# Splitting the expert search on the vector engine: side top-16s after the first dot group, pair search inside the second

A Trainium2 kernel in raw Bass, reviewed for correctness before it was run.

## The reference

~~~python
import jax, jax.numpy as jnp
from jax import lax
import numpy as np
D_MODEL = 1024
BATCH = 1
SEQ = 256
DEPTH = 2
N_A_LAYERS = DEPTH // 2
N_B_LAYERS = DEPTH - N_A_LAYERS
CONV_WIDTH = 3
SB_HEADS = 16
SB_HEAD_DIM = D_MODEL // SB_HEADS
Q_BLOCK = 128
PEER_HEADS = 8
PEER_N_KEYS = 128
PEER_N_EXPERTS = PEER_N_KEYS * PEER_N_KEYS
PEER_KEY_DIM = 128
PEER_QUERY_DIM = 2 * PEER_KEY_DIM
PEER_TOPK = 16
TOKEN_CHUNK = 128
RMS_EPS = 1e-6
kernel_name = "yoco_shortconv_stickbreaking_peer"
def rmsnorm(x, g):
    xf = x.astype(jnp.float32)
    y = xf * lax.rsqrt(jnp.mean(xf * xf, axis=-1, keepdims=True) + RMS_EPS)
    return (y * g.astype(jnp.float32)).astype(x.dtype)
def short_conv_mixer(xn, w_in, conv_k, w_out):
    L = xn.shape[1]
    b_gate, c_gate, h = jnp.split(xn @ w_in, 3, axis=-1)
    u = c_gate * h
    up = jnp.pad(u, ((0, 0), (CONV_WIDTH - 1, 0), (0, 0)))
    conv = up[:, 0:L] * conv_k[0]
    for i in range(1, CONV_WIDTH):
        conv = conv + up[:, i:i + L] * conv_k[i]
    return (b_gate * conv) @ w_out
def stick_breaking_attention(q, k, v):
    B, S, H, Dh = q.shape
    nb = S // Q_BLOCK
    scale = Dh ** -0.5
    q_blocks = q.reshape(B, nb, Q_BLOCK, H, Dh).transpose(1, 0, 3, 2, 4)
    k_pos = jnp.arange(S)
    def one_block(args):
        q_blk, blk = args
        z = jnp.einsum('bhqd,bhkd->bhqk', q_blk, k).astype(jnp.float32) * scale
        q_pos = blk * Q_BLOCK + jnp.arange(Q_BLOCK)
        causal = k_pos[None, :] < q_pos[:, None]
        log_not = jnp.where(causal, jax.nn.log_sigmoid(-z), 0.0)
        after = lax.cumsum(log_not, axis=3, reverse=True) - log_not
        w = jnp.where(causal, jnp.exp(jax.nn.log_sigmoid(z) + after), 0.0)
        return jnp.einsum('bhqk,bhkd->bhqd', w.astype(v.dtype), v)
    out = lax.map(one_block, (q_blocks, jnp.arange(nb)))
    return out.transpose(1, 0, 3, 2, 4).reshape(B, S, H * Dh)
def peer_ffn(xn, w_query, subkeys, u_tbl, v_tbl):
    B, S, D = xn.shape
    tok = xn.reshape(-1, TOKEN_CHUNK, D)
    def one_chunk(xc):
        C = xc.shape[0]
        q = (xc @ w_query).reshape(C, PEER_HEADS, 2, PEER_KEY_DIM)
        s = jnp.einsum('chpd,hpnd->chpn', q, subkeys).astype(jnp.float32)
        s1, i1 = lax.top_k(s[:, :, 0], PEER_TOPK)
        s2, i2 = lax.top_k(s[:, :, 1], PEER_TOPK)
        cand = (s1[..., :, None] + s2[..., None, :]).reshape(C, PEER_HEADS, PEER_TOPK * PEER_TOPK)
        top_s, top_c = lax.top_k(cand, PEER_TOPK)
        idx = (jnp.take_along_axis(i1, top_c // PEER_TOPK, axis=-1) * PEER_N_KEYS
               + jnp.take_along_axis(i2, top_c % PEER_TOPK, axis=-1))
        gate = jax.nn.softmax(top_s, axis=-1)
        act = jax.nn.gelu(jnp.einsum('chkd,cd->chk', u_tbl[idx], xc).astype(jnp.float32), approximate=False)
        coef = (gate * act).astype(xc.dtype)
        return jnp.einsum('chk,chkd->cd', coef, v_tbl[idx])
    return lax.map(one_chunk, tok).reshape(B, S, D)
def setup_inputs(seed: int = 0) -> dict:
    key = jax.random.key(seed)
    ks = jax.random.split(key, 16)
    D = D_MODEL
    f32 = jnp.float32
    nrm = lambda k, shape, s: jax.random.normal(k, shape, f32) * s
    return {
        "x": nrm(ks[0], (BATCH, SEQ, D), 1.0),
        "norm_mix": 1.0 + nrm(ks[1], (DEPTH, D), 0.02),
        "norm_ffn": 1.0 + nrm(ks[2], (DEPTH, D), 0.02),
        "conv_w_in": nrm(ks[3], (N_A_LAYERS, D, 3 * D), D ** -0.5),
        "conv_kernel": nrm(ks[4], (N_A_LAYERS, CONV_WIDTH, D), CONV_WIDTH ** -0.5),
        "conv_w_out": nrm(ks[5], (N_A_LAYERS, D, D), D ** -0.5),
        "norm_kv": 1.0 + nrm(ks[6], (D,), 0.02),
        "w_kv": nrm(ks[7], (D, 2 * SB_HEADS * SB_HEAD_DIM), D ** -0.5),
        "attn_w_q": nrm(ks[8], (N_B_LAYERS, D, SB_HEADS * SB_HEAD_DIM), D ** -0.5),
        "attn_w_o": nrm(ks[9], (N_B_LAYERS, SB_HEADS * SB_HEAD_DIM, D), D ** -0.5),
        "peer_w_query": nrm(ks[10], (DEPTH, D, PEER_HEADS * PEER_QUERY_DIM), D ** -0.5),
        "peer_subkeys": nrm(ks[11], (DEPTH, PEER_HEADS, 2, PEER_N_KEYS, PEER_KEY_DIM), PEER_KEY_DIM ** -0.5),
        "peer_u": nrm(ks[12], (DEPTH, PEER_N_EXPERTS, D), D ** -0.5),
        "peer_v": nrm(ks[13], (DEPTH, PEER_N_EXPERTS, D), PEER_HEADS ** -0.5),
        "norm_final": 1.0 + nrm(ks[14], (D,), 0.02),
    }
def reference(x, norm_mix, norm_ffn, conv_w_in, conv_kernel, conv_w_out, norm_kv, w_kv,
              attn_w_q, attn_w_o, peer_w_query, peer_subkeys, peer_u, peer_v, norm_final):
    B, S, D = x.shape
    h = x
    k_shared = None
    v_shared = None
    for layer in range(DEPTH):
        xn = rmsnorm(h, norm_mix[layer])
        if layer < N_A_LAYERS:
            h = h + short_conv_mixer(xn, conv_w_in[layer], conv_kernel[layer], conv_w_out[layer])
        else:
            j = layer - N_A_LAYERS
            q = (xn @ attn_w_q[j]).reshape(B, S, SB_HEADS, SB_HEAD_DIM)
            h = h + stick_breaking_attention(q, k_shared, v_shared) @ attn_w_o[j]
        h = h + peer_ffn(rmsnorm(h, norm_ffn[layer]), peer_w_query[layer], peer_subkeys[layer],
                         peer_u[layer], peer_v[layer])
        if layer == N_A_LAYERS - 1:
            k_flat, v_flat = jnp.split(rmsnorm(h, norm_kv) @ w_kv, 2, axis=-1)
            k_shared = k_flat.reshape(B, S, SB_HEADS, SB_HEAD_DIM).transpose(0, 2, 1, 3)
            v_shared = v_flat.reshape(B, S, SB_HEADS, SB_HEAD_DIM).transpose(0, 2, 1, 3)
    return rmsnorm(h, norm_final)
_drawn_inputs = setup_inputs
def setup_inputs(seed=0):
    import zlib
    import numpy as np
    out = dict(_drawn_inputs(seed))
    spreads = {}
    factors = {'norm_kv': 3.89, 'norm_final': 2.877}
    for name, (base, spread) in spreads.items():
        noise = np.random.default_rng([zlib.crc32(name.encode()), seed]).standard_normal(out[name].shape)
        drawn = base * np.exp(spread * noise) if base else spread * noise
        out[name] = __import__('jax').numpy.asarray(drawn.astype(out[name].dtype))
    for name, factor in factors.items():
        out[name] = (out[name] * factor).astype(out[name].dtype)
    return out
~~~

## The kernel before

This version passed the check below.

Parts that the change does not touch are left out, as marked.

~~~python
from contextlib import ExitStack
import concourse.bass as bass
from concourse import mybir
F32 = mybir.dt.float32
U32 = mybir.dt.uint32
ALU = mybir.AluOpType
ACT = mybir.ActivationFunctionType
AX_X = mybir.AxisListType.X
P = 128
EPS = 1e-6
FOUND = -3.0e38
MASKED = -1.0e4
COLS = 256
W_RING = 3
W_KEPT = 4
U_SLOTS = 8
V_SLOTS = 8
GROUP = 8
def trunk(nc, x, norm_mix, norm_ffn, conv_w_in, conv_kernel, conv_w_out, norm_kv, w_kv,
          attn_w_q, attn_w_o, peer_w_query, peer_subkeys, peer_u, peer_v, norm_final, out):
    _, T, D = x.shape
    LAYERS, HEADS, _, KEYS, KD = peer_subkeys.shape
    EXPERTS = peer_u.shape[1]
    TAPS = conv_kernel.shape[1]
    CH = T // P
    KT = D // P
    TOPK = 16
    DH = 64
    PAIRS = D // (2 * DH)
    NH = CH * HEADS
    STEPS = LAYERS * NH
    GROUPS = TOPK // GROUP
    assert (CH, KEYS, KD, COLS) == (2, P, P, 2 * P) and GROUPS == 2 and D == PAIRS * P and KT == PAIRS
    W_EARLY = (U_SLOTS + V_SLOTS) // 2
    assert U_SLOTS == GROUP and V_SLOTS == GROUP and TAPS == 3 and LAYERS == 2
    NB = D // COLS
    BY_DVE = GROUP // 2
    SLOTS = HEADS * GROUPS
# ... lines 39 to 50 left out
    PARTS = ((2, "act"), (1, "dve"), (0, "dve"))
    BOTH = 1
# ... lines 53 to 58 left out
    FIRST = 3
# ... lines 60 to 70 left out
    QUERIED = {1: [(0, 2)], 2: [(1, hd) for hd in range(FIRST)]}
# ... lines 72 to 92 left out
    PROJECTED = {1: [("key", 0), ("qry", 0), ("val", 0)], 2: [("z", 0), ("key", 1), ("qry", 1)],
# ... lines 94 to 97 left out
    GAINS = [(9, 0), (13, 1)]
# ... lines 99 to 133 left out
    for j in range(NB):
        for part, _ in PARTS:
            stream(conv_w_in[0], part * D + j * COLS, FILL["conv", "both" if j < BOTH else 1, j, part], "conv", j, part)
        if j == 1:
            stream(peer_subkeys[0], None, FILL["subkeys", 0, 3], "subkeys", 0)
    for q in range(NB):
        stream(conv_w_out[0], q * COLS, ("half", q // 2), "out0", q)
    for hd in range(HEADS):
        stream(peer_w_query[0], hd * COLS, FILL["query", 0, "both" if hd >= FIRST else 1, hd], "query", 0, hd)
    for c in range(CH):
        for t in sorted(PROJECTED):
            for name, j in PROJECTED[t]:
                if name in ("key", "qry", "val"):
                    w, first = {"key": (w_kv, 0), "qry": (attn_w_q[0], 0), "val": (w_kv, D)}[name]
                    stream(w, first + j * COLS, FILL[name, c, j], name, c, j)
            if t == 6 and c == 0:
                stream(peer_subkeys[1], None, FILL["subkeys", 1, 3], "subkeys", 1)
        for q in range(NB if c == 0 else 0):
            stream(attn_w_o[0], q * COLS, FILL["out", 1, q], "out", q)
        for hd in range(HEADS):
            stream(peer_w_query[1], hd * COLS, FILL["query", 1, c, hd], "query", 1 + c, hd)
    KEPT = W_RING + W_EARLY
    EARLY_SLOTS = [0, 1, 2, 3, 4, 5, 6, 7, 8, 9, 10, 1, 2, 11, 12, 13, 14, 15]
    assert len(EARLY_SLOTS) == BLOCK["query", 0, 0] + 1 and W_RING == 3 and KEPT == 11
    w_slot, ringed = list(EARLY_SLOTS), 0
    for m in range(len(EARLY_SLOTS), len(blocks)):
        kept = m - BLOCK["out", 0]
        w_slot.append(KEPT + kept if 0 <= kept < W_KEPT else ringed % W_RING)
        ringed += not 0 <= kept < W_KEPT
    def before_in_slot(m):
        earlier = [b for b in range(m) if w_slot[b] == w_slot[m]]
        return (earlier[-1] if earlier else None), len(earlier)
    NORM_ORDER = [("mix0", 0), ("mix0", 1), ("ffn0", 0), ("ffn0", 1), ("kv", 0), ("ffn1", 0), ("kv", 1), ("ffn1", 1),
                  ("final", 0), ("final", 1)]
    with ExitStack() as ctx:
        def sb(name, shape, dt=F32):
            return ctx.enter_context(nc.sbuf_tensor(name, shape, dt))
        def sem(name):
            return ctx.enter_context(nc.semaphore(name))
# ... lines 173 to 207 left out
        coef = [sb(f"coef{b}", [P, TOPK]) for b in range(2)]
        diag = sb("diag", [P, GROUP, P])
        keyT = sb("keyT", [P, KT, T])
        value = sb("value", [P, CH, D])
# ... lines 212 to 236 left out
        sums = ctx.enter_context(nc.psum_tensor("sums", [P, 4, 512], F32))
        banks = ctx.enter_context(nc.psum_tensor("banks", [P, 4, 512], F32))
# ... lines 239 to 298 left out
        def _(sp):
# ... lines 300 to 306 left out
            for m, (w, col) in enumerate(blocks):
                before, _ = before_in_slot(m)
                if before is not None:
                    wait_freed(sp, before)
                at = w_place[w_slot[m]]
                if col is None:
                    sp.dma_start(at.rearrange("p k n -> p (k n)").rearrange("p (k n) -> p k n", n=KD),
                                 w.rearrange("h s n d -> n (h s) d")).then_inc(w_landed[w_slot[m]], 16)
                else:
                    sp.dma_start(at, w.rearrange("(k p) n -> p k n", p=P)[:, :, col:col + COLS]).then_inc(w_landed[w_slot[m]], 16)
            for c in range(CH):
                sp.wait_ge(normed, normed_count("final", c))
# ... lines 319 to 321 left out
        def _(pool):
# ... lines 323 to 343 left out
            def gather_pair(i):
                for b in range(2):
# ... lines 346 to 348 left out
                    for g in range(GROUPS):
                        for j in range(GROUP):
                            if not (isinstance(n, int) and n == 0 and g == 0):
                                pool.wait_ge(dot_done, GROUP * (GROUPS * n + g - 1) + j + 1)
                                pool.sem_inc(slot_clear, 1)
                            elif j % 2 == 0:
                                early_weights_used(j)
                            k = g * GROUP + j
                            pool.indirect_dma_start(
                                u_row[j], None, u_table,
                                bass.IndirectOffsetOnAxis(ap=expert[b][:, k:k + 1], axis=0)).then_inc(u_landed[j], 16)
                        for j in range(GROUP):
                            k = g * GROUP + j
                            if isinstance(n, int) and n == 0 and g == 0:
                                if k % 2 == 0:
# ... lines 364 to 367 left out
                            pool.indirect_dma_start(
                                v_row[j], None, v_table,
                                bass.IndirectOffsetOnAxis(ap=expert[b][:, k:k + 1], axis=0)).then_inc(v_landed[j], 16)
            gather_pair(0)
# ... lines 372 to 374 left out
        def _(pe):
# ... lines 376 to 415 left out
            def score(layer, c, hd):
                wait_read(pe, "query", layer, c, hd)
                bank = take("score", layer, c, hd)
                for at in range(CH if c == "both" else 1):
                    for p in range(2):
                        last = nc.tensor.matmul(bank[:, (2 * at + p) * P:(2 * at + p + 1) * P],
                                                queryT[:, hd % 2, p, at * P:(at + 1) * P], subT[:, 2 * hd + p, :],
                                                start=True, stop=True)
                last.then_inc(bank_done, 1)
            def combine(n, b, g, end=TOPK):
                if g == 0 and not (isinstance(n, int) and n < 2):
                    pe.wait_ge(head_added, n - 1)
                for k in range(g * GROUP, min(end, (g + 1) * GROUP)):
                    pe.wait_ge(diag_ready, TOPK * n + k + 1)
                    pe.wait_ge(v_landed[k % V_SLOTS], 16 * (GROUPS * n + g + 1))
                    for half in range(2):
                        last = nc.tensor.matmul(sums[:, 2 * b + half, :], diag[:, k % GROUP, :],
                                                v_row[k % V_SLOTS][:, half * 512:(half + 1) * 512],
                                                start=(k == 0), stop=(k == end - 1))
# ... lines 435 to 455 left out
            def logits(c, j):
                for e in range(2):
                    bank, r = take("z", c, j, e), slice(e * DH, (e + 1) * DH)
                    for blk in range(1 - c, 2):
                        kc = c - 1 + blk
                        for q in range(2):
                            at, hp = 2 * blk + q, 2 * j + q
                            last = nc.tensor.matmul(bank[:, at * P:(at + 1) * P], keyT[r, hp, kc * P:(kc + 1) * P],
                                                    qryT[c][r, hp, :], start=(at == 2 - 2 * c), stop=True,
                                                    skip_group_check=True)
                    last.then_inc(bank_done, 1)
# ... lines 467 to 571 left out
            for c in range(CH):
                for t in range(SLOTS):
                    n = HEADS * (1 + c) + t // GROUPS
                    combine(n, n % 2, t % GROUPS)
                    mixer_slot(c, t)
            first = (STEPS - HEADS) // 2
            combine(2 * first, 0, 0)
            for hd in (6, 7, 8):
                if hd < HEADS:
                    query(1, 1, hd)
                score(1, 1, hd - 1)
            combine(2 * first, 0, 1)
            for g in range(GROUPS):
                combine(2 * first + 1, 1, g)
            with pe.Fori(first + 1, STEPS // 2 - 1) as i:
                combine_pair(i)
            for g in range(GROUPS):
# ... lines 589 to 593 left out
        def _(act):
# ... lines 595 to 635 left out
            def gates(n, b):
                act.wait_ge(top_ready, n + 1)
                nc.scalar.activation(gate[b][:], top[b][:], ACT.Exp, bias=negmax[:, b:b + 1],
                                     accum_out=gate_sum[:, b:b + 1]).then_inc(gate_done, 1)
            def weigh(n, b, g, part=None):
                js = range(GROUP) if part is None else range(part * GROUP // 2, (part + 1) * GROUP // 2)
                ks = slice(g * GROUP + js.start, g * GROUP + js.stop)
                act.wait_ge(dot_done, TOPK * n + ks.stop)
                nc.scalar.activation(gelu[b][:, ks], dots[b][:, ks], ACT.Gelu).then_inc(gelu_done, 1)
# ... lines 645 to 647 left out
                for j in js:
                    k = g * GROUP + j
                    if not (isinstance(n, int) and n == 0 and g == 0):
                        act.wait_ge(v_used, TOPK * n + k - GROUP + 1)
                    nc.scalar.activation(diag[:, j, :], ident[:], ACT.Copy, scale=coef[b][:, k:k + 1]).then_inc(diag_ready, 1)
            def weigh_pair(i, last=False):
                for b in range(2):
                    n = 2 * i + b
                    weigh(n, b, 0)
                    if not (last and b == 1):
                        gates(n + 1, 1 - b)
                    if last and b == 1:
# ... lines 660 to 697 left out
                             scale=1.0 if name == "key" else float(DH) ** -0.5)
                if t == 7 and c == 0:
                    turned_subkeys(1)
                if (t, c) in GAINS:
                    act.wait_ge(normed, normed_count(*(("ffn0", 1), ("ffn1", 1))[c]))
                    for half in range(2):
                        read(("gain", c, half), gain[:, half * 512:(half + 1) * 512])
                if t == 12:
                    turned_norm("ffn1", c, kvT)
                    queries(1, c, 0)
                for hd in {13: [1], 14: [2, 3], 15: [4, 5]}.get(t, []):
                    queries(1, c, hd)
                    scored(1, c, hd - 1)
            nc.scalar.preload_act_table_set("natural_log_exp_and_others")
            for c in range(CH):
                norm_sums("mix0", c)
            act.wait_ge(consts, 10)
            read(("vectors",), vecs[:, :], lambda bank: bank[:, 0:48])
            def conv_group(c, j):
                at = slice(0, T) if c == "both" else slice(c * P, (c + 1) * P)
                n = at.stop - at.start
                read(("conv", c, j, 2), conv_h[:, j % 2, :, at],
                     lambda bank: bank[:, 0:2 * n].rearrange("p (s t) -> p s t", s=2))
            for j in range(NB):
                if j >= 2:
                    wait_read(act, "conv", "both" if j - 2 < BOTH else 0, j - 2, 1)
                conv_group("both" if j < BOTH else 0, j)
            norm_sums("ffn0", 0)
            conv_group(1, BOTH)
            turned_subkeys(0)
            turned_norm("ffn0", 0, xT[:, :, 0:P])
            queries(0, 0, 0)
            scored(0, 0, 0)
            for j in range(BOTH + 1, NB):
                if j >= BOTH + 2:
                    wait_read(act, "conv", 1, j - 2, 1)
                conv_group(1, j)
                if j == BOTH + 1:
                    gates(0, 0)
            weigh(0, 0, 0)
            queries(0, 0, 1)
            scored(0, 0, 1)
            for n in range(4):
                for g in range(GROUPS):
                    t = GROUPS * n + g
                    if t > 0:
                        weigh(n, n % 2, g)
                    if g == 0:
                        gates(n + 1, 1 - n % 2)
                    if t == 1:
                        nc.scalar.preload_act_table_set("natural_log_exp_and_others")
                        norm_sums("ffn0", 1)
                    if t == 2:
                        turned_norm("ffn0", 1, xT[:, :, P:T])
                    for c, hd in QUERIED.get(t, []):
                        queries(0, c, hd)
                        scored(0, c, hd)
            with act.Fori(2, HEADS // 2) as i:
                weigh_pair(i)
            for c in range(CH):
                for t in range(SLOTS):
                    n = HEADS * (1 + c) + t // GROUPS
                    weigh(n, n % 2, t % GROUPS)
                    if t == SLOTS - 1 or (t % GROUPS == 0 and t < SLOTS - GROUPS):
                        gates(n + 1, 1 - n % 2)
                    mixer_slot(c, t)
            first = (STEPS - HEADS) // 2
            weigh(2 * first, 0, 0)
            gates(2 * first + 1, 1)
            nc.scalar.preload_act_table_set("natural_log_exp_and_others")
            norm_sums("final", 0)
            for hd in (6, 7, 8):
                if hd < HEADS:
                    queries(1, 1, hd)
                scored(1, 1, hd - 1)
            weigh(2 * first, 0, 1)
            weigh(2 * first + 1, 1, 0)
            gates(2 * first + 2, 0)
            weigh(2 * first + 1, 1, 1)
            with act.Fori(first + 1, STEPS // 2 - 1) as i:
                weigh_pair(i)
            weigh_pair(STEPS // 2 - 1, last=True)
            nc.scalar.preload_act_table_set("natural_log_exp_and_others")
            norm_sums("final", 1)
        @block.vector
        def _(dve):
            done = [0]
            def mark(ins):
                ins.then_inc(dve_step, 1)
                done[0] = done[0] + 1
                return done[0]
            def need(value):
                dve.wait_ge(dve_step, value)
            def need_apart(value):
                need(value)
                if not isinstance(value, int):
                    dve.sem_inc(search_clear, 1)
            def norm_stream(norm, c):
                mean, y, r, t = (stat[:, q, c:c + 1] for q in (1, 3, 4, 5))
                dve.wait_ge(squares, normed_count(norm, c))
                nc.vector.tensor_scalar(mean, stat[:, 0, c:c + 1], 1.0 / D, EPS, ALU.mult, ALU.add).then_inc(means, 1)
                dve.wait_ge(estimates, normed_count(norm, c))
                need(mark(nc.vector.tensor_tensor(t, y, y, ALU.mult)))
                need(mark(nc.vector.tensor_tensor(t, t, mean, ALU.mult)))
                need(mark(nc.vector.tensor_scalar(t, t, -0.5, 1.5, ALU.mult, ALU.add)))
                need(mark(nc.vector.tensor_tensor(r, y, t, ALU.mult)))
                if norm in ("mix0", "kv"):
                    nc.vector.tensor_scalar(xn[:, c, :], h[:, c, :], r, None, ALU.mult).then_inc(normed, 1)
                else:
                    if norm == "ffn0":
                        dve.wait_ge(gain_loaded, 16)
                    else:
                        wait_read(dve, "gain", norm == "final", 1)
                    nc.vector.scalar_tensor_tensor(out=xn[:, c, :], in0=h[:, c, :], scalar=r, in1=gain[:],
                                                   op0=ALU.mult, op1=ALU.mult).then_inc(normed, 1)
            def turned_norm(norm, c, outs):
                for half in range(2):
                    wait_filled(dve, "turn", norm, c, half)
                    for t, (dst, col) in enumerate(outs):
                        g = vecs[:, col + 4 * half:col + 4 * half + 4].unsqueeze(2).to_broadcast([P, 4, P])
                        ins = nc.vector.tensor_tensor(dst[:, 4 * half:4 * half + 4, :],
                                                      bank_of("turn", norm, c, half).rearrange("p (k t) -> p k t", t=P), g, ALU.mult)
                    ins.then_inc(bank_read["dve"], 1)
            def add_mixer(c):
                for half in range(2):
                    dve.wait_ge(out_done, 2 * c + half + 1)
                    at = h[:, c, half * 512:(half + 1) * 512]
                    nc.vector.tensor_tensor(at, sums[:, 2 * c + half, :], at, ALU.add).then_inc(out_added, 1)
            def top16(values, indices, src, scratch, start):
                need_apart(start)
                a = mark(nc.vector.max(values[:, 0:8], src))
                need_apart(a)
                r = mark(nc.vector.match_replace(scratch, values[:, 0:8], src, FOUND))
                mark(nc.vector.max_index(indices[:, 0:8], values[:, 0:8], src))
                need_apart(r)
                b = mark(nc.vector.max(values[:, 8:16], scratch))
                need_apart(b)
                return mark(nc.vector.max_index(indices[:, 8:16], values[:, 8:16], scratch))
            def find_experts(n, at, b, layer):
                s = mark(nc.vector.tensor_copy(srch, scores[:, bass.ds(at, 1), :].rearrange("p a k -> p (a k)")))
                for p in range(2):
                    e = top16(side_v[:, p, :], side_i[:, p, :], srch[:, p * KEYS:(p + 1) * KEYS],
                              srch2[:, p * KEYS:(p + 1) * KEYS], s)
                need(e)
                c = mark(nc.vector.tensor_tensor(cand.rearrange("p (a b) -> p a b", b=TOPK),
                                                 side_v[:, 0, :].unsqueeze(2).to_broadcast([P, TOPK, TOPK]),
                                                 side_v[:, 1, :].unsqueeze(1).to_broadcast([P, TOPK, TOPK]), ALU.add))
                e = top16(top[b][:], cand_i[:], cand, cand2, c)
                need(e)
                nc.vector.tensor_scalar(negmax[:, b:b + 1], top[b][:, 0:1], -1.0, None, ALU.mult).then_inc(top_ready, 1)
                mark(nc.vector.tensor_scalar(digit[:, 0, :], cand_i[:], 4, None, ALU.logical_shift_right))
                d = mark(nc.vector.tensor_scalar(digit[:, 1, :], cand_i[:], TOPK - 1, None, ALU.bitwise_and))
                need(d)
                d = mark(nc.vector.tensor_tensor(pick.rearrange("p a k j -> p (a k) j"),
                                                 digit[:].rearrange("p a k -> p (a k)").unsqueeze(2).to_broadcast([P, 2 * TOPK, TOPK]),
                                                 iota[:].unsqueeze(1).to_broadcast([P, 2 * TOPK, TOPK]), ALU.is_equal))
                need(d)
                d = mark(nc.vector.tensor_tensor(pick, pick,
                                                 side_i[:].unsqueeze(2).to_broadcast([P, 2, TOPK, TOPK]), ALU.mult))
                need(d)
                d = mark(nc.vector.tensor_reduce(picked[:].rearrange("p a k -> p (a k)"),
                                                 pick.rearrange("p a k j -> p (a k) j"), AX_X, ALU.add))
                need(d)
                d = mark(nc.vector.scalar_tensor_tensor(out=expert_f[:], in0=picked[:, 0, :], scalar=float(KEYS),
                                                        in1=picked[:, 1, :], op0=ALU.mult, op1=ALU.add))
                need(d)
                nc.vector.tensor_scalar(expert[b][:], expert_f[:], float(layer * EXPERTS), None, ALU.add).then_inc(expert_ready, 1)
            def dot_group(n, chunk, b, g, js=range(GROUP)):
                for j in js:
                    k = g * GROUP + j
                    dve.wait_ge(u_landed[j], 16 * (GROUPS * n + g + 1))
                    nc.vector.scalar_tensor_tensor(out=u_row[j], in0=u_row[j], scalar=1.0,
                                                   in1=xn[:, bass.ds(chunk, 1), :].rearrange("p c d -> p (c d)"),
                                                   op0=ALU.mult, op1=ALU.mult,
                                                   accum_out=dots[b][:, k:k + 1]).then_inc(dot_done, 1)
            def add_head(n, chunk, b, rows=TOPK):
                dve.wait_ge(v_used, TOPK * n + rows)
                at = h[:, bass.ds(chunk, 1), :].rearrange("p c d -> p (c d)")
                nc.vector.tensor_tensor(at, sums[:, 2 * b:2 * b + 2, :].rearrange("p a d -> p (a d)"), at,
                                        ALU.add).then_inc(head_added, 1)
            def coefficients(n, b, g, part=None):
                dve.wait_ge(gelu_done, GROUPS * n + g + 1 + (part or 0))
                if g == 0:
                    dve.wait_ge(gate_done, n + 1)
                    need(mark(nc.vector.reciprocal(gate_inv[:, b:b + 1], gate_sum[:, b:b + 1])))
                js = range(GROUP) if part is None else range(part * GROUP // 2, (part + 1) * GROUP // 2)
                ks = slice(g * GROUP + js.start, g * GROUP + js.stop)
                nc.vector.scalar_tensor_tensor(out=coef[b][:, ks], in0=gelu[b][:, ks], scalar=gate_inv[:, b:b + 1],
                                               in1=gate[b][:, ks], op0=ALU.mult, op1=ALU.mult).then_inc(coef_ready, 1)
            def step(n, b, chunk, before, at, layer, look=True, scored=None):
                dot_group(n, chunk, b, 0)
                if not (isinstance(n, int) and n == 0):
                    add_head(n - 1, before, 1 - b)
                coefficients(n, b, 0)
                if scored:
                    wait_read(dve, *scored)
                if look:
                    find_experts(n + 1, at, 1 - b, layer)
            def second_group(n, b, chunk):
                dot_group(n, chunk, b, 1)
                coefficients(n, b, 1)
            def expert_pair(i, chunk, layer, last=False):
                scored = ("score", 0, "both", HEADS - 1) if layer == 0 else ("score", 1, chunk, HEADS - 1)
                for b in range(2):
                    n = 2 * i + b
                    step(n, b, chunk, chunk, n + 1 - NH * layer, layer, look=not (last and b == 1), scored=scored)
                    if last and b == 1:
                        for part in range(2):
                            dot_group(n, chunk, b, 1, range(part * GROUP // 2, (part + 1) * GROUP // 2))
                            coefficients(n, b, 1, part)
                    else:
                        second_group(n, b, chunk)
            def looped_pairs(first, end, per, chunk, layer):
                start = done[0]
                with dve.Fori(first, end) as i:
                    done[0] = start - per * first + per * i
                    expert_pair(i, chunk, layer)
                done[0] = start + per * (end - first)
            def z_banks(c, j):
                return banks[:, 2:4, (1 - c) * T:]
            def softplus(c, j):
                dve.wait_ge(log_done, NB * c + j + 1)
                s = notlog[:, :, (1 - c) * T:]
                need(mark(nc.vector.scalar_tensor_tensor(out=s, in0=z_banks(c, j), scalar=0.0, in1=soft[:, :, (1 - c) * T:],
                                                         op0=ALU.max, op1=ALU.add)))
                d = notlog[:, :, T:].rearrange("p e (q t) -> p e q t", t=P)
                nc.vector.tensor_tensor(d, d, keep[:].unsqueeze(1).unsqueeze(1).to_broadcast([P, 2, 2, P]),
                                        ALU.mult).then_inc(soft_ready, 1)
            def exponent(c, j):
                dve.wait_ge(expo_ready, NB * c + j + 1)
                if c:
                    nc.vector.tensor_scalar(soft[:, :, 0:T], banks[:, 2:4, 0:T], 0.0, None, ALU.min)
                for e in range(2):
                    nc.vector.scalar_tensor_tensor(out=soft[:, e, T:].rearrange("p (q t) -> p q t", t=P),
                                                   in0=bank_of("z", c, j, e)[:, T:].rearrange("p (q t) -> p q t", t=P),
                                                   scalar=0.0, in1=hide[:].unsqueeze(1).to_broadcast([P, 2, P]),
                                                   op0=ALU.min, op1=ALU.add).then_inc(bank_read["dve"], 1)
            def mixer_slot(c, t):
                if t == 0:
                    norm_stream("kv", c)
                if t == 1:
                    turned_norm("kv", c, [(kvT, 2 * KT), (mixT, KT)])
                if t in (3, 5, 7, 9):
                    softplus(c, (t - 3) // 2)
                if t in (4, 6, 8, 10):
                    exponent(c, (t - 4) // 2)
                if t == 12:
                    for q in range(NB):
                        wait_filled(dve, "out", c, q)
                        at = h[:, c, q * COLS:(q + 1) * COLS]
                        nc.vector.tensor_tensor(at, bank_of("out", c, q)[:, 0:COLS], at, ALU.add).then_inc(bank_read["dve"], 1)
                    norm_stream("ffn1", c)
            for b in range(2):
                mark(nc.vector.memset(conv_u[:, b, :, 0:TAPS - 1], 0.0))
            for c in range(CH):
                norm_stream("mix0", c)
            wait_read(dve, "vectors")
            for c in range(CH):
                turned_norm("mix0", c, [(xT[:, :, c * P:(c + 1) * P], 0)])
            def conv_group(c, j):
                at = slice(0, T) if c == "both" else slice(c * P, (c + 1) * P)
                n = at.stop - at.start
                u, y = conv_u[:, j % 2], conv_y[:, j % 2, :, at]
                c_bank, b_bank = (bank_of("conv", c, j, part)[:, 0:2 * n].rearrange("p (s t) -> p s t", s=2) for part in (1, 0))
                wait_read(dve, "conv", c, j, 2)
                wait_filled(dve, "conv", c, j, 1)
                nc.vector.tensor_tensor(u[:, :, TAPS - 1 + at.start:TAPS - 1 + at.stop], c_bank, conv_h[:, j % 2, :, at],
                                        ALU.mult).then_inc(bank_read["dve"], 1)
                wait_read(dve, "conv", c, j, 1)
                if c == 0:
                    mark(nc.vector.tensor_copy(conv_halo[:, j], u[:, :, P:P + TAPS - 1]))
                elif c == 1:
                    need(mark(nc.vector.tensor_copy(u[:, :, P:P + TAPS - 1], conv_halo[:, j])))
                written = [0, 0]
                for i in range(TAPS):
                    for s in range(2):
                        src = u[:, s, at.start + i:at.stop + i]
                        tap = vecs[:, (3 + i) * KT + 2 * j + s:(3 + i) * KT + 2 * j + s + 1]
                        if i == 0:
                            written[s] = mark(nc.vector.tensor_scalar(y[:, s, :], src, tap, None, ALU.mult))
                        else:
                            need(written[s])
                            written[s] = mark(nc.vector.scalar_tensor_tensor(out=y[:, s, :], in0=src, scalar=tap, in1=y[:, s, :],
                                                                             op0=ALU.mult, op1=ALU.add))
                need(written[1])
                wait_filled(dve, "conv", c, j, 0)
                nc.vector.tensor_tensor(gatedT[:, 2 * j:2 * j + 2, at], b_bank, y, ALU.mult).then_inc(bank_read["dve"], 1)
            for j in range(NB):
                conv_group("both" if j < BOTH else 0, j)
            add_mixer(0)
            norm_stream("ffn0", 0)
            wait_read(dve, "score", 0, 0, 0)
            find_experts(0, 0, 0, 0)
            for j in range(BOTH, NB - 1):
                conv_group(1, j)
            dot_group(0, 0, 0, 0)
            conv_group(1, NB - 1)
            coefficients(0, 0, 0)
            wait_read(dve, "score", 0, 0, 1)
            find_experts(1, 1, 1, 0)
            second_group(0, 0, 0)
            add_mixer(1)
            norm_stream("ffn0", 1)
            for n in range(1, 4):
                before = done[0]
                step(n, n % 2, 0, 0, n + 1, 0, scored=("score", 0, "both" if n + 1 >= FIRST else 0, n + 1))
                second_group(n, n % 2, 0)
                per = 2 * (done[0] - before)
            looped_pairs(2, HEADS // 2, per, 0, 0)
            for c in range(CH):
                chunk = 1 - c
                for t in range(SLOTS):
                    hd = t // GROUPS
                    n = HEADS * (1 + c) + hd
                    b = n % 2
                    if t % GROUPS == 0:
                        look = hd + 1 < HEADS
                        step(n, b, chunk, chunk if hd else c, n + 1 - NH * c, c, look,
                             ("score", 1, 0, hd + 1) if c == 1 and look else None)
                    else:
                        second_group(n, b, chunk)
                    if t == SLOTS - 1:
                        wait_read(dve, "score", 1, c, 0)
                        find_experts(n + 1, n + 1 - NH, 1 - b, 1)
                    mixer_slot(c, t)
            first = (STEPS - HEADS) // 2
            step(2 * first, 0, 1, 0, HEADS + 1, 1, scored=("score", 1, 1, 1))
            norm_stream("final", 0)
            second_group(2 * first, 0, 1)
            step(2 * first + 1, 1, 1, 1, HEADS + 2, 1, scored=("score", 1, 1, 2))
            second_group(2 * first + 1, 1, 1)
            looped_pairs(first + 1, STEPS // 2 - 1, per, 1, 1)
            expert_pair(STEPS // 2 - 1, 1, 1, last=True)
            for k in range(TOPK - BY_DVE, TOPK):
                if k == TOPK - 2:
                    add_head(STEPS - 1, 1, 1, TOPK - BY_DVE)
                    dve.wait_ge(head_added, STEPS)
                j = k % V_SLOTS
                dve.wait_ge(v_landed[j], 16 * (GROUPS * (STEPS - 1) + 2))
                if k == TOPK - BY_DVE:
                    dve.wait_ge(coef_ready, GROUPS * STEPS + 1)
                need(mark(nc.vector.scalar_tensor_tensor(out=h[:, 1, :], in0=v_row[j], scalar=coef[1][:, k:k + 1],
                                                         in1=h[:, 1, :], op0=ALU.mult, op1=ALU.add)))
            dve.sem_inc(stream_ready, 1)
            norm_stream("final", 1)
_INS = ["x", "norm_mix", "norm_ffn", "conv_w_in", "conv_kernel", "conv_w_out", "norm_kv", "w_kv", "attn_w_q",
        "attn_w_o", "peer_w_query", "peer_subkeys", "peer_u", "peer_v", "norm_final"]
def kernel(**inputs):
    import numpy as _np
    import concourse.bacc as _bacc
    from concourse import mybir as _mybir
    from concourse.bass_utils import run_bass_kernel_spmd as _run
    nc = _bacc.Bacc("TRN2", target_bir_lowering=False, num_devices=1)
    arrays, args = {}, []
    for name in _INS:
        a = _np.ascontiguousarray(inputs[name])
        arrays[f"in_{name}"] = a
        args.append(nc.dram_tensor(f"in_{name}", a.shape, _mybir.dt.from_np(a.dtype), kind="ExternalInput").ap())
    shape = inputs["x"].shape
    args.append(nc.dram_tensor("out_stream", shape, _mybir.dt.float32, kind="ExternalOutput").ap())
    trunk(nc, *args)
    r = _run(nc, [arrays], core_ids=[0])
    return r.results[0]["out_stream"]
~~~

## The change

The search for the next head's experts is cut in two. `find_sides` takes the top 16 of each score half right after the first group's coefficients. `find_pairs` forms the candidates, finds the final top 16 and writes the expert indices halfway through the second group's dots. This spreads the long run of dependent vector instructions between dot products that wait on gathered rows, so the search fills time in which rows are still landing.

~~~diff
--- before.py
+++ after.py
@@ -781,8 +781,9 @@
             norm_sums("final", 1)
         @block.vector
         def _(dve):
             done = [0]
+            sides_found = [None]
             def mark(ins):
                 ins.then_inc(dve_step, 1)
                 done[0] = done[0] + 1
                 return done[0]
@@ -833,13 +834,18 @@
                 b = mark(nc.vector.max(values[:, 8:16], scratch))
                 need_apart(b)
                 return mark(nc.vector.max_index(indices[:, 8:16], values[:, 8:16], scratch))
             def find_experts(n, at, b, layer):
+                find_sides(at)
+                find_pairs(n, b, layer)
+            def find_sides(at):
                 s = mark(nc.vector.tensor_copy(srch, scores[:, bass.ds(at, 1), :].rearrange("p a k -> p (a k)")))
                 for p in range(2):
                     e = top16(side_v[:, p, :], side_i[:, p, :], srch[:, p * KEYS:(p + 1) * KEYS],
                               srch2[:, p * KEYS:(p + 1) * KEYS], s)
-                need(e)
+                sides_found[0] = e
+            def find_pairs(n, b, layer):
+                need(sides_found[0])
                 c = mark(nc.vector.tensor_tensor(cand.rearrange("p (a b) -> p a b", b=TOPK),
                                                  side_v[:, 0, :].unsqueeze(2).to_broadcast([P, TOPK, TOPK]),
                                                  side_v[:, 1, :].unsqueeze(1).to_broadcast([P, TOPK, TOPK]), ALU.add))
                 e = top16(top[b][:], cand_i[:], cand, cand2, c)
@@ -891,11 +897,14 @@
                 coefficients(n, b, 0)
                 if scored:
                     wait_read(dve, *scored)
                 if look:
-                    find_experts(n + 1, at, 1 - b, layer)
-            def second_group(n, b, chunk):
-                dot_group(n, chunk, b, 1)
+                    find_sides(at)
+            def second_group(n, b, chunk, layer=None):
+                dot_group(n, chunk, b, 1, range(GROUP // 2))
+                if layer is not None:
+                    find_pairs(n + 1, 1 - b, layer)
+                dot_group(n, chunk, b, 1, range(GROUP // 2, GROUP))
                 coefficients(n, b, 1)
             def expert_pair(i, chunk, layer, last=False):
                 scored = ("score", 0, "both", HEADS - 1) if layer == 0 else ("score", 1, chunk, HEADS - 1)
                 for b in range(2):
@@ -905,9 +914,9 @@
                         for part in range(2):
                             dot_group(n, chunk, b, 1, range(part * GROUP // 2, (part + 1) * GROUP // 2))
                             coefficients(n, b, 1, part)
                     else:
-                        second_group(n, b, chunk)
+                        second_group(n, b, chunk, layer)
             def looped_pairs(first, end, per, chunk, layer):
                 start = done[0]
                 with dve.Fori(first, end) as i:
                     done[0] = start - per * first + per * i
@@ -1000,9 +1009,9 @@
             norm_stream("ffn0", 1)
             for n in range(1, 4):
                 before = done[0]
                 step(n, n % 2, 0, 0, n + 1, 0, scored=("score", 0, "both" if n + 1 >= FIRST else 0, n + 1))
-                second_group(n, n % 2, 0)
+                second_group(n, n % 2, 0, 0)
                 per = 2 * (done[0] - before)
             looped_pairs(2, HEADS // 2, per, 0, 0)
             for c in range(CH):
                 chunk = 1 - c
@@ -1014,19 +1023,19 @@
                         look = hd + 1 < HEADS
                         step(n, b, chunk, chunk if hd else c, n + 1 - NH * c, c, look,
                              ("score", 1, 0, hd + 1) if c == 1 and look else None)
                     else:
-                        second_group(n, b, chunk)
+                        second_group(n, b, chunk, c if hd + 1 < HEADS else None)
                     if t == SLOTS - 1:
                         wait_read(dve, "score", 1, c, 0)
                         find_experts(n + 1, n + 1 - NH, 1 - b, 1)
                     mixer_slot(c, t)
             first = (STEPS - HEADS) // 2
             step(2 * first, 0, 1, 0, HEADS + 1, 1, scored=("score", 1, 1, 1))
             norm_stream("final", 0)
-            second_group(2 * first, 0, 1)
+            second_group(2 * first, 0, 1, 1)
             step(2 * first + 1, 1, 1, 1, HEADS + 2, 1, scored=("score", 1, 1, 2))
-            second_group(2 * first + 1, 1, 1)
+            second_group(2 * first + 1, 1, 1, 1)
             looped_pairs(first + 1, STEPS // 2 - 1, per, 1, 1)
             expert_pair(STEPS // 2 - 1, 1, 1, last=True)
             for k in range(TOPK - BY_DVE, TOPK):
                 if k == TOPK - 2:
~~~

## The check

The check is the build for the chip, then a run in the instruction-level simulator with its race detector on. The run must end, and the outputs must be finite and agree with the reference within bounds. The ways it can end:

A. it passes
B. a data race: two accesses to the same memory (SBUF, PSUM or DRAM) that nothing orders, a PSUM bank conflict among them
C. a semaphore race: a wait that different increments can meet, or an increment or clear that is not ordered with a wait and can change what the wait sees
D. deadlock or hang: instructions wait on each other for ever, whether the build finds the cycle, the simulator stops, or the run times out
E. NaN or inf turns up in an output or on the way
F. wrong values: finite, but they differ from the reference by more than the check allows
G. a read of memory that was never written or still holds another tile's data, or an access out of bounds
H. the build refuses the kernel: no space, an operand or instruction that the hardware rules do not allow, or a check of the builder such as low-precision accumulation
I. the chip stops the program with an error

## The review, before the run

**Cross-engine order around `top_ready` (least trusted).** `find_pairs` alone raises `top_ready`, through `tensor_scalar(negmax...).then_inc(top_ready, 1)`. ScalarE consumes it in `gates`: `act.wait_ge(top_ready, n + 1)`. Before the change, `step(n)` raised it to n+2 before VectorE went on. Now `step(n)` ends with `find_sides(at)`, and the increment comes in the following `second_group`. Anything VectorE does between those two calls must not need ScalarE work that sits behind `gates(n + 1)`.

There are two such places.

1. Layer 1 after the slots: STEPS = 32, HEADS = 8, so `first` = 12 and n = 24.
   - VectorE runs `step(2 * first, ...)`, then `norm_stream("final", 0)`, then `second_group(2 * first, 0, 1, 1)`.
   - ScalarE runs `weigh(2 * first, 0, 0)`, `gates(2 * first + 1, 1)`, a table preload, then `norm_sums("final", 0)`.
   - `gates(25)` waits for `top_ready` >= 26. Searches for heads 0 to 24 have given 25. The 26th comes from `find_pairs(25)`, inside `second_group(24)`.
   - VectorE is stopped before that by `dve.wait_ge(squares, normed_count(norm, c))`. The body of `norm_sums` is left out, but its pairing with `norm_stream` makes it the source of `squares`. It stands behind the blocked `gates`, which closes a cycle.

2. The slot loop meets the same shape earlier, at c = 0, t = 0, n = 8.
   - ScalarE runs `weigh(8, 0, 0)`, `gates(9, 1)`, then `mixer_slot(0, 0)`. `gates(9)` needs `top_ready` = 10, and 9 have been given.
   - VectorE runs `step(8, ...)`, then `mixer_slot(0, 0)`, which is `norm_stream("kv", 0)`. `find_pairs(9)` comes only at t = 1.
   - The kv squares need chunk 0 of `h` complete, and `add_head(7)` does that inside this same `step`. No visible ScalarE call before `mixer_slot(0, 0)` can produce them. The body is left out, so this is an inference, but a strong one.
   - Slot t = 12 repeats the pattern with `norm_stream("ffn1", c)`.

No other engine can raise `top_ready`, so neither wait is released.

**Prologue and loops.** For n = 1 to 3 and in `looped_pairs`, `step` and `second_group` are adjacent on VectorE. `find_pairs` needs the group-1 rows for j = 0 to 3. Those need group-0 dots and v slots freed by earlier `combine` calls, not `gates(n + 1)`. Safe. At t = 15 the whole `find_experts` is still called, as before.

**`dve_step` counts.** The number of `mark` calls per head is unchanged, so `per` holds. `sides_found[0]` is set in the same trip that uses it, as an integer or a loop expression. Later norm marks only push the semaphore further past it. Safe.

**`side_v`, `side_i`.** They must now live across half a dot group and sometimes a mixer slot. The visible VectorE code there writes `u_row`, `dots`, `stat`, `xn`, `soft` and `h`, not these tensors. Safe as far as shown.

**`top`, `negmax`, `expert`.** They are written later than before, so old readers have more time. `add_head(n - 1)` waits for all v uses of head n-1 before `expert[1 - b]` is rewritten. Its old `gates` reader was awaited through `gate_done`. Safe.

**GpSimd.** Gathers for head n+1 need its experts, but the remaining dots of head n use rows already requested from head n's indices. There is no cycle through the pool queue.

**Look flags.** `step` with `look=False` at hd = 7 pairs with `layer=None` in `second_group`. The last head bypasses `second_group`. `find_sides` and `find_pairs` calls match one to one.

**Numerics, shapes, space.** The operands and arithmetic are the same, with no new tile and no new operand form.

A: 3%, B: 1%, C: 1%, D: 93%, E: 0%, F: 1%, G: 0%, H: 1%, I: 0%

Forecast: D

## The result

The version deadlocked.

~~~text
DeadlockException: Deadlock detected!
simulate(): machine quiescent with 26 timeline(s) still parked — deadlock:
  core 0 I-100: parked on SemWait { wait: SyncWait { sync_type: semaphore, id: 137, ant_name: Some("bank_done"), wait_mode: sem_ge_imm, wait_value: Some(59), wait_reg: None }, receive_overhead_ns: 0 }
  core 0 I-2291: parked on SemWait { wait: SyncWait { sync_type: semaphore, id: 145, ant_name: Some("normed"), wait_mode: sem_ge_imm, wait_value: Some(5), wait_reg: None }, receive_overhead_ns: 12 }
  core 0 I-5306: parked on DeviceAcquire { device: Engine { engine: Activation, component: WAIT_STAGE }, role: OTHER, parts: DeviceParts { mask: 65535, mode: 0 } }
  core 0 I-5306: parked on SemWait { wait: SyncWait { sync_type: semaphore, id: 147, ant_name: Some("top_ready"), wait_mode: sem_ge_imm, wait_value: Some(10), wait_reg: None }, receive_overhead_ns: 8 }
  core 0 I-5307: parked on DeviceAcquire { device: Engine { engine: Activation, component: WAIT_STAGE }, role: OTHER, parts: DeviceParts { mask: 65535, mode: 0 } }
  core 0 I-5309: parked on DeviceAcquire { device: Engine { engine: Activation, component: WAIT_STAGE }, role: OTHER, parts: DeviceParts { mask: 65535, mode: 0 } }
  core 0 I-5311: parked on DeviceAcquire { device: Engine { engine: Activation, component: WAIT_STAGE }, role: OTHER, parts: DeviceParts { mask: 65535, mode: 0 } }
  core 0 I-5313: parked on DeviceAcquire { device: Engine { engine: Activation, component: WAIT_STAGE }, role: OTHER, parts: DeviceParts { mask: 65535, mode: 0 } }
  core 0 I-5315: parked on DeviceAcquire { device: Engine { engine: Activation, component: WAIT_STAGE }, role: OTHER, parts: DeviceParts { mask: 65535, mode: 0 } }
  core 0 I-5317: parked on DeviceAcquire { device: Engine { engine: Activation, component: WAIT_STAGE }, role: OTHER, parts: DeviceParts { mask: 65535, mode: 0 } }
  core 0 I-7493: parked on SemWait { wait: SyncWait { sync_type: semaphore, id: 142, ant_name: Some("squares"), wait_mode: sem_ge_imm, wait_value: Some(5), wait_reg: None }, receive_overhead_ns: 7 }
  core 0 I-7495: parked on DeviceAcquire { device: Engine { engine: DVE, component: WAIT_STAGE }, role: OTHER, parts: DeviceParts { mask: 65535, mode: 0 } }
  core 0 I-7497: parked on DeviceAcquire { device: Engine { engine: DVE, component: WAIT_STAGE }, role: OTHER, parts: DeviceParts { mask: 65535, mode: 0 } }
  core 0 I-7499: parked on DeviceAcquire { device: Engine { engine: DVE, component: WAIT_STAGE }, role: OTHER, parts: DeviceParts { mask: 65535, mode: 0 } }
[cut]
~~~

## The repair

A later version passed the same check. Against the failing version:

~~~diff
--- before.py
+++ after.py
@@ -1017,28 +1017,31 @@
                 chunk = 1 - c
                 for t in range(SLOTS):
                     hd = t // GROUPS
                     n = HEADS * (1 + c) + hd
                     b = n % 2
                     if t % GROUPS == 0:
                         look = hd + 1 < HEADS
                         step(n, b, chunk, chunk if hd else c, n + 1 - NH * c, c, look,
                              ("score", 1, 0, hd + 1) if c == 1 and look else None)
+                        if look:
+                            find_pairs(n + 1, 1 - b, c)
                     else:
-                        second_group(n, b, chunk, c if hd + 1 < HEADS else None)
+                        second_group(n, b, chunk)
                     if t == SLOTS - 1:
                         wait_read(dve, "score", 1, c, 0)
                         find_experts(n + 1, n + 1 - NH, 1 - b, 1)
                     mixer_slot(c, t)
             first = (STEPS - HEADS) // 2
             step(2 * first, 0, 1, 0, HEADS + 1, 1, scored=("score", 1, 1, 1))
+            find_pairs(2 * first + 1, 1, 1)
             norm_stream("final", 0)
-            second_group(2 * first, 0, 1, 1)
+            second_group(2 * first, 0, 1)
             step(2 * first + 1, 1, 1, 1, HEADS + 2, 1, scored=("score", 1, 1, 2))
             second_group(2 * first + 1, 1, 1, 1)
             looped_pairs(first + 1, STEPS // 2 - 1, per, 1, 1)
             expert_pair(STEPS // 2 - 1, 1, 1, last=True)
             for k in range(TOPK - BY_DVE, TOPK):
                 if k == TOPK - 2:
                     add_head(STEPS - 1, 1, 1, TOPK - BY_DVE)
                     dve.wait_ge(head_added, STEPS)
                 j = k % V_SLOTS
~~~

## Which parts matter

Each of these was run through the same check:

- only the part of the repair at lines 1026 to 1027 (from `else:`) of the failing version: deadlocked, as before
- only the part of the repair at lines 1034 to 1035 (from `norm_stream("final", 0)`) of the failing version: deadlocked, as before

## Why

**The fault.** The change moved the only printed increment of `top_ready` past a wait that depends on it. `find_pairs` raises the semaphore through `.then_inc(top_ready, 1)` on the `negmax` instruction. Before the change, all of `find_experts` ran inside `step`. After it, `step` ends with `find_sides(at)`, and `find_pairs(n + 1, ...)` runs inside the following `second_group`. ScalarE did not move its consumer, `gates(n + 1, 1 - n % 2)`, which begins with `act.wait_ge(top_ready, n + 1)` on its own argument.

**The count.** `top_ready` is raised as follows before the slot loop:
- `find_experts(0, ...)` and `find_experts(1, ...)` give 2.
- `second_group` for n = 1 to 3 gives 3 more.
- `looped_pairs(2, HEADS // 2, ...)` covers n = 4 to 7 and gives 4 more.

The total is 9, covering heads 0 to 8. At c = 0, t = 0, n is 8 and `gates(9, 1)` needs 10.

**The cycle.**
- ScalarE's order is `weigh(8, 0, 0)`, `gates(9, 1)`, `mixer_slot(0, 0)`.
- VectorE's order is `step(8, ...)`, `mixer_slot(0, 0)` and, only at t = 1, `second_group` with `find_pairs(9)`.

VectorE's slot 0 is `norm_stream("kv", 0)`, which starts with `dve.wait_ge(squares, normed_count(norm, c))`. In `NORM_ORDER`, `("kv", 0)` is the fifth entry.

The report shows both halves: `Some("top_ready")` with `wait_value: Some(10)`, on an instruction also listed as acquiring the Activation wait stage, and `Some("squares")` with `wait_value: Some(5)`. ScalarE's `mixer_slot` is left out where it would emit these squares. They need chunk 0 of `h` after `add_head(7)`, which runs inside this same `step(8)`, and no visible ScalarE call before `gates(9)` can supply them. So ScalarE waits for an increment that VectorE issues after its wait, and VectorE waits for squares that ScalarE issues after its own. The `normed` wait for 5 follows from this, since `.then_inc(normed, 1)` ends the same `norm_stream`. The `bank_done` wait fits as a further consequence, but which increment it lacks cannot be read from the printed code.

**The second place.** The first step after the slot loop has n = 24. By the code, 25 increments come before its search: 9, then 7 + 1 for each of the two chunks. ScalarE runs `gates(2 * first + 1, 1)`, which needs 26, before `norm_sums("final", 0)`. VectorE runs `norm_stream("final", 0)` before `second_group(2 * first, 0, 1, 1)`, which holds `find_pairs(25)`. The order of these calls can be read in printed code; that `norm_sums` raises `squares` is inferred, since its body is left out.

**The repair.** In the slot loop it calls `find_pairs(n + 1, 1 - b, c)` right after `step`, before `mixer_slot`, and drops the layer argument from `second_group`, so the search is not done twice. At n = 24 it calls `find_pairs(2 * first + 1, 1, 1)` before `norm_stream("final", 0)` and again drops the argument.

Either part alone still deadlocked, so both are needed. The slot-loop part leaves the cycle at n = 24. The part at n = 24 leaves the cycle at n = 8, which comes first. The reports of those two runs are not printed, so the stopping points are read from the code.

This is a cure: it restores the increment ahead of the foreign wait. The split stays in the prologue, in both looped regions, in `second_group(2 * first + 1, 1, 1, 1)` and in the b = 0 half of the last `expert_pair`. There `second_group` directly follows `step`, and the passing version keeps it. The halved dot groups and `sides_found` have no part in the fault.

Slot t = 12 holds the same cycle by inference: the ffn1 squares need the output columns that VectorE adds to `h` after that slot's `step`, and `step` needs `weigh(n, ...)`, which ScalarE follows with `gates(n + 1, ...)`. The printed code does not settle whether even slots 4 to 10 would also have stopped. The repair covers them all.

## On a chip

The same waits would hang on a chip, because the increment that would release each one stands behind the other; the page "Debugging Trainium Hangs" of the Trainium skill lists an unsatisfiable set of semaphore waits as a cause of kernel hangs. This rests on that page and on the code order; nothing was run on a chip.

## The review in hindsight

The review was right and named both places that the repair changes. The deciding step was to ask what VectorE does between `step` and `second_group`, now that "`find_pairs` alone raises `top_ready`". It then placed `gates(25)` before `norm_sums("final", 0)` and `gates(9)` before `mixer_slot(0, 0)` on ScalarE. Its number for the slot loop, "`gates(9)` needs `top_ready` = 10, and 9 have been given", is the wait value in the report. It marked as an inference that the kv squares lie in the omitted ScalarE `mixer_slot`, and supported it with `add_head(7)`.

Its remark that slot t = 12 repeats the pattern comes without an argument of its own, and the ScalarE body that would emit the ffn1 squares is not printed; it holds by the same kind of inference as slot 0. The forecast did not depend on it.

Its clearance of the prologue and loops, where `step` and `second_group` are adjacent, agrees with the passing version, which keeps the split there.

## What to carry to other kernels

When a change moves an instruction that raises a semaphore later in its engine's order, list every wait that engine now meets before it. For each such wait, find the producer and check that it does not stand behind a wait for the moved increment, on its own engine or through another engine. Do this at every call site: here the split was harmless where the two halves were adjacent and deadlocked where a norm stood between them. Fixing one such site was not enough here, since each half of the repair alone still deadlocked.
